# A change to a kernel

A Trainium2 kernel in raw Bass. Each change is traced through the code before it is run; then its result is given, and at the end why.

## The inputs

From the reference program:

~~~python
D_MODEL = 1024
BATCH = 1
SEQ = 256
DEPTH = 2
N_EVEN = (DEPTH + 1) // 2
N_ODD = DEPTH // 2
D_PLE = 256
D_FF = 4 * D_MODEL
DN_ALPHA = (2.0 * DEPTH) ** 0.25
DN_BETA = (8.0 * DEPTH) ** -0.25
LN_EPS = 1e-5
NEG = -1e30
A_HEADS = 4
A_DH = D_MODEL // 8
A_W = A_HEADS * A_DH
A_CONV = 4
A_CHUNK = 64
B_HEADS = 8
B_DH = 64
B_W = B_HEADS * B_DH
B_KV = 2
B_HPG = B_HEADS // B_KV
B_KVW = B_KV * B_DH
B_CMP_LEN = 32
B_CMP_STRIDE = 16
B_CMP_HID = 128
B_SEL_BLK = 64
B_SEL_N = 16
B_WIN = 512
B_QBLK = 64
C_HEADS = 8
C_DN = 128
C_DR = 64
C_DV = 128
C_QL = 512
C_KVL = 256
C_IDX_HEADS = 8
C_IDX_DH = 64
C_IDX_DR = 32
C_TOPK = 256
C_QBLK = 128
ROPE_BASE = 10000.0
EVEN_SIZES = (A_W, A_W, A_W, A_W, A_HEADS, A_HEADS, B_W, B_KVW, B_KVW, B_KVW, B_KVW, B_KVW, B_KVW, 3 * B_HEADS)
ODD_SIZES = (C_QL, C_KVL, C_DR, C_IDX_DH, C_IDX_HEADS)
N_MIXERS = 4
GROUP_W = D_MODEL // N_MIXERS
HEAD_DIM = 64
N_HEADS = GROUP_W // HEAD_DIM
D_FF_2 = 2816
FFN_RESID = 0.5
SC_WIDTH = 3
def setup_inputs(seed=0):
    out = dict(first_inputs(seed))
    for name, value in second_inputs(seed + 1).items():
        if name != "x":
            out[name + "_2"] = value
    return out
def setup_inputs(seed=0):
    import zlib
    import numpy as np
    out = dict(_drawn_inputs(seed))
    spreads = {}
    factors = {'e_a_i_b': 8.0,
     'e_a_norm': 7.669,
     'e_b_cmp_pos': 5.885,
     'e_b_g_b': 8.0,
     'o_q_norm': 6.538,
     'o_kv_norm': 8.0,
     'o_ik_g': 6.574,
     'o_ik_b': 7.288}
    for name, (base, spread) in spreads.items():
        noise = np.random.default_rng([zlib.crc32(name.encode()), seed]).standard_normal(out[name].shape)
        drawn = base * np.exp(spread * noise) if base else spread * noise
        out[name] = __import__('jax').numpy.asarray(drawn.astype(out[name].dtype))
    for name, factor in factors.items():
        out[name] = (out[name] * factor).astype(out[name].dtype)
    return out
~~~

## The kernel

This version passes the check below. Parts that the changes do not touch are left out, as marked.

~~~python
from contextlib import ExitStack
import numpy as np
from concourse import mybir
F32 = mybir.dt.float32
I32 = mybir.dt.int32
ALU = mybir.AluOpType
ACT = mybir.ActivationFunctionType
AX_X = mybir.AxisListType.X
P = 128
T = 256
D = 1024
KD = D // P
# ... lines 13 to 19 left out
PROJ2 = 21
# ... lines 21 to 23 left out
UNITS2 = 2 * 3 * FF2 + PROJ2 + KD
# ... lines 25 to 28 left out
FFN_UNITS = (EVEN_UNITS, EVEN_UNITS + TAIL_UNITS + ODD_UNITS,
             *(FIRST_UNITS + l * UNITS2 + n * (3 * FF2 + PROJ2 + KD) for l in range(LAYERS) for n in range(2)))
SCW, CMW = 3, 31
# ... lines 32 to 59 left out
OWN_TAPS, PRODUCTS = 16, 4
ADDED = 2 * CMW - OWN_TAPS
# ... lines 62 to 64 left out
    at, out = 0, {}
# ... lines 66 to 72 left out
PER_LAYER = {"unit": UNITS2, "proj": PROJ2, "even": (PROJ2 + 1) // 2, "odd": PROJ2 // 2}
# ... lines 74 to 78 left out
    def mark(self, label):
        assert self.labels[self.marked % len(self.labels)] == label, (self.labels[self.marked % len(self.labels)], label)
        self.marked += 1
        return self.sem, 1
    def at(self, label, layer=0):
        return self.sem, self.labels.index(label) + 1 + layer * len(self.labels)
class Walk:
# ... lines 86 to 88 left out
    def value(self, what, more=0):
        return self.n[what] + more
# ... lines 91 to 94 left out
class Core:
    def __init__(self, nc, ctx):
# ... lines 97 to 101 left out
        self.sq = self.tiles("sq", KD)
        self.tmp = self.tiles("tmp", KD)
        self.cat = self.tiles("cat", KD)
        self.spare = self.sb("spare", 1)
        self.std = self.tiles("std", 2)
# ... lines 107 to 115 left out
        self.even_out = self.sem("even_out")
        self.odd_out = self.sem("odd_out")
# ... lines 118 to 142 left out
        self.h_sums = flat(self.sq).rearrange("p (s k c) -> p s k c", s=4, k=4)
        self.x_sums = flat(self.cat).rearrange("p (b s c) -> p b s c", b=HELD, s=4)
        self.silu = [flat(self.hid), flat(self.hid_act)]
        self.shared, self.upper, self.lower = flat(self.hid), flat(self.hid_act), flat(self.rstd)
        self.copied = flat(self.std)
# ... lines 148 to 153 left out
    def bank(self, i, width=T):
        return self.psum[:, i, :].rearrange("p (n t) -> p n t", t=width)
# ... lines 156 to 158 left out
    def eps(self, value):
        a = COLC["eps"][0] + EPS[value]
# ... lines 161 to 163 left out
        self.ap, self.at, self.top = ap, 0, 0
# ... lines 165 to 260 left out
class Ffn:
    def __init__(self, n):
        before = [self.shape(i) for i in range(n)]
        self.gated, self.tiles, self.ins, self.pairs, self.jobs, self.downs = self.shape(n)
        self.n, self.units, self.lead = n, FFN_UNITS[n], LEADS[n]
        self.lead0 = sum(LEADS[:n])
        self.hid0 = sum(x[1] for x in before)
        self.job0 = sum(x[4] + x[5] for x in before)
        self.own = 0 if self.lead else 1
        self.pool0 = sum(x == 0 for x in LEADS[:n])
        self.dve0 = self.job0 - self.pool0
        self.down0 = sum(x[5] for x in before)
        self.pair0 = sum(x[3] for x in before)
        self.silu0 = sum(x[3] for x in before if x[0])
# ... lines 275 to 322 left out
def pe_ffn(k, b, pe, w, fn, n_in, n_out, early, src, turn_out=True, freed=None):
# ... lines 324 to 415 left out
        bank, lhs, rhs = {
            1: (4, f1[:, low], a[:, 0:512]), 2: (0, f2[:, low], c[:, 0:512]), 3: (1, x[:, 3, :], c[:, 512:1024]),
            4: (2, f2[:, high], s[:, 3, :]), 5: (6, x[:, 0, :], s[:, 0, :]), 6: (5, x[:, 1, :], s[:, 1, :]),
            7: (3, x[:, 2, :], s[:, 2, :])}[name]
# ... lines 420 to 476 left out
    for p in last_pairs:
        if p == fn.downs - 1 and turn_out:
# ... lines 479 to 560 left out
    at = 6 * fn.n
# ... lines 562 to 577 left out
def pool_inner_sums(k, b, pool, fn, between=None):
    low, high = half(0), half(1)
    for p in range(fn.downs):
# ... lines 581 to 591 left out
        if between is not None and p in (HELD, HELD + 2):
            between((p - HELD) // 2)
# ... lines 594 to 599 left out
    for tt in range(2):
# ... lines 601 to 617 left out
def act_half_square(k, s, act, tt, src, scale, eps, done=None):
# ... lines 619 to 654 left out
    for tt in range(2):
# ... lines 656 to 690 left out
def dve_rms_gained(k, s, dve, g, n, tt, gain, turning=None):
# ... lines 692 to 703 left out
class Second:
    def __init__(self, k, arena):
# ... lines 706 to 712 left out
        self.zd = tiles(2)
# ... lines 714 to 718 left out
        self.na = tiles(2)
        self.w1, self.nw, self.u = tiles(2), tiles(2), tiles(2)
        self.run, self.run_before, self.e_inv, self.e_before = self.w1, self.nw, self.u, self.na
# ... lines 722 to 724 left out
        self.at, self.rt, self.bt, self.kt = tiles(2), tiles(2), tiles(2), tiles(2)
        self.v_tok, self.a_tok = tiles(2), tiles(2)
        self.b_tok, self.k_tok = tiles(2), tiles(2)
# ... lines 728 to 731 left out
        self.m = [chunked(k.sq, i) for i in range(4)] + [chunked(k.tmp, i) for i in range(2)] + whole[0:2]
# ... lines 733 to 738 left out
        self.on_stats = [small[:, 64 * i + 24:64 * i + 32].rearrange("p (h c) -> p h c", h=4) for i in range(2)]
        self.on_std = [small[:, 64 * i + 32:64 * i + 36] for i in range(2)]
# ... lines 741 to 743 left out
        self.vsq, self.vc = k.hid, k.hid_act
        self.t2, self.vn = k.cat[:, 4:6, :], k.cat[:, 6:8, :]
# ... lines 746 to 754 left out
        self.squares = k.sq[:, 0:4, :].rearrange("p n t -> p (n t)")
        self.scaled = k.sq[:, 4:8, :].rearrange("p n t -> p (n t)")
        self.y_std, self.x_half, self.x_new, self.x_std = (sem(f"residual_{n}") for n in (
            "std", "new_half", "new", "new_std"))
        self.y_squared, self.y_gained = sem("rows_half_squared"), sem("rows_half_gained")
        self.y = self.z[:, 4:8, :].rearrange("p n t -> p (n t)")
        self.gain_loaded = sem("post_gain_loaded")
        self.padded = sem("zeros_written")
        self.params = sem("params_loaded")
        tt = lambda *names: [f"{n}.{i}" for n in names for i in range(2)]
# ... lines 765 to 779 stand in the diff
        a, b = COL2[name]
        return self.par[:, a:b] if i is None else self.par[:, a + i:a + i + n]
def matrix(h, tt):
    return h % 2 * 4 + h // 2 * 2 + tt
def head_rows(h):
# ... lines 785 to 791 stand in the diff
    def carry():
        return mm(k.psum[0:HEAD, 7, 511:512], k.c("ones")[:, 0:HEAD], k.c("ones")[:, 0:1])
    def at(steps, label):
        return steps.at(label, l)
    def mm(out, lhsT, rhs, start=True, stop=True):
        return pe.matmul(out, lhsT, rhs, start=start, stop=stop, skip_group_check=True)
    def channel_sums(name, what, buf, bank):
        if what == "sq":
            pe.wait_ge(*at(s.act, f"{name}.sq"))
        for i in range(2):
            last = mm(k.bank(bank)[:, 0, :], k.c("ones"), buf[:, i, :], i == 0, i == 1)
        last.then_inc(*s.pe.mark(f"{name}.{what}"))
    for l in range(LAYERS):
# ... lines 805 to 821 left out
        def tile_half(n, part):
            if part == 0:
                free = n - 4 if n < 12 else n - 2
                pe.wait_ge(k.even_out if n % 2 == 0 else k.odd_out,
                           w.value("even" if n % 2 == 0 else "odd", free // 2 + 1))
# ... lines 827 to 874 left out
        pe.wait_ge(k.odd_out, w.value("odd", 6))
        pe.wait_ge(k.even_out, w.value("even", 7))
        channel_sums("vn", "sum", s.z[:, 10:12, :], 5)
# ... lines 878 to 882 left out
        pe.wait_ge(*at(s.dve, "vn.xc"))
        chunk_pairs("ak", (4, 5), s.kt, s.at)
        pe.wait_ge(*at(s.dve, "rkr"))
        mm(k.psum[:, 1, :], k.c("block64"), s.rkr.rearrange("p n t -> p (n t)")).then_inc(*s.pe.mark("bonus"))
# ... lines 887 to 890 left out
        prod("n1", 0, m[2], s.n[0])
        tile_half(15, 0)
        pe.wait_ge(*at(s.dve, "ak"))
        channel_sums("vn", "sq", s.vsq, 5)
# ... lines 895 to 897 left out
        pe.wait_ge(*at(s.dve, "n1"))
        prod("n2", 3, m[0], s.n[1])
        tile_half(16, 0)
        pe.wait_ge(*at(s.act, "p8"))
        pe.wait_ge(*at(s.dve, "n2"))
        prod("n3", 0, m[2], s.n[0])
        tile_half(16, 1)
        pe.wait_ge(*at(s.dve, "vn"))
        for c in range(2):
            for i in range(2):
                last = pe.transpose(k.bank(4, P)[:, c * 2 + i, :], s.vn[:, i, c * P:c * P + P], k.c("ident"))
        last.then_inc(*s.pe.mark("v_norm_tok"))
        pe.wait_ge(*at(s.dve, "n3"))
# ... lines 911 to 915 left out
        token_pairs("rb", (0, 1), s.bt, s.rt)
# ... lines 917 to 919 left out
        token_pairs("rk", (4, 5), s.kt, s.rt)
        tile_half(17, 1)
        pe.wait_ge(*at(s.act, "far"))
        prod("x1", 2, m[3], s.n[1])
        tile_half(18, 0)
        pe.wait_ge(*at(s.dve, "rb.1"))
        turn(s.at, 1, "a_tok")
        turn(s.pc[:, 4:6, :], 3, "v_tok")
        pe.wait_ge(*at(s.dve, "x1"))
        prod("x2", 0, m[3], s.n[0])
        pe.wait_ge(*at(s.dve, "rk.1"))
        turn(s.bt, 4, "b_tok")
        turn(s.kt, 5, "k_tok")
        tile_half(18, 1)
        pe.wait_ge(*at(s.act, "a_tok"))
        for i in range(2):
            for c in range(2):
                out = k.bank(1)[:, i, c * P:c * P + P]
                mm(out, k.c("headsel")[0:4, i * P:i * P + P], s.p("sg_b")[0:4, :], True, False)
                for h in (2 * i, 2 * i + 1):
                    rows, _ = head_rows(h)
                    last = mm(k.bank(1)[rows, i, c * P:c * P + P], s.vn_tok[:, c, h * HEAD:h * HEAD + HEAD],
                              s.sg_wt[:, h * P:h * P + P], False, True)
# ... lines 943 to 948 stand in the diff
        for h in range(4):
            rows, i = head_rows(h)
            for tt in range(2):
                for n, c in enumerate(chunks):
                    last = mm(k.bank(2 + n, CHUNK)[rows, 2 * i + tt, :], s.a_tok[c, tt, h * HEAD:h * HEAD + HEAD],
                              s.n[0][c, matrix(h, tt), :])
        last.then_inc(*s.pe.mark("na"))
        pe.wait_ge(*at(s.act, "b_tok"))
        for tt in range(2):
            for h in range(4):
                for c in chunks:
                    last = mm(k.bank(4)[c, tt, h * HEAD:h * HEAD + HEAD], m[5][c, matrix(h, tt), :],
                              s.v_tok[c, tt, h * HEAD:h * HEAD + HEAD])
        last.then_inc(*s.pe.mark("w1"))
        tile_half(19, 1)
        pe.wait_ge(*at(s.act, "k_tok"))
        pe.wait_ge(*at(s.dve, "w1"))
        for tt in range(2):
            for h in range(4):
                for c in chunks:
                    last = mm(k.bank(5)[c, tt, h * HEAD:h * HEAD + HEAD], s.n[0][c, matrix(h, tt), :],
# ... lines 970 to 977 stand in the diff
                assert i == OUT_ROWS[len(rows_of)]
                rows_of[i] = pe_take(k, pe, w)
            last = mm(k.psum[:, 2 * tt + b, :], k.cat[:, i, half(tt)], rows_of[i][:, b * 512:b * 512 + 512],
                      i == OUT_ROWS[0], i == OUT_ROWS[-1])
            if tt == 0 and len(rows_of) == 1 and b == 0:
                pe_hand_back(k, w, last)
            if tt == 1 and b == 0 and i != OUT_ROWS[0]:
                pe_hand_back(k, w, last, 1)
            return last
        def out_row(i, tt):
            out_part(i, tt, 0)
            return out_part(i, tt, 1)
        def chunk_rows(c):
            return slice(CHUNK * (c % 2), CHUNK * (c % 2) + CHUNK), c // 2
        def before_chunk(c):
# ... lines 993 to 995 left out
            for h in range(4):
                rows, i = head_rows(h)
                last = mm(k.psum[tok, 4 + h % 2, i * HEAD:i * HEAD + HEAD], s.na[rows, i, c * CHUNK:c * CHUNK + CHUNK],
                          s.state[rows, c, i, :])
            last.then_inc(*s.pe.mark(f"u{c}"))
        def state_growth(c):
            tok, tt = chunk_rows(c)
            carry()
            for h in range(4):
                rows, i = head_rows(h)
                cols = slice(h * HEAD, h * HEAD + HEAD)
                out = k.psum[rows, 7, i * HEAD:i * HEAD + HEAD]
# ... lines 1008 to 1014 stand in the diff
                at_bank, d = bank + h % 2, slice(i * HEAD, i * HEAD + HEAD)
                mm(k.psum[:, at_bank, d], m[6][:, matrix(h, tt), :], s.u[:, tt, cols], True, False)
                mm(k.psum[:, at_bank, d], m[7][:, matrix(h, tt), :], s.v_tok[:, tt, cols], False, False)
                for c in (2 * tt, 2 * tt + 1):
# ... lines 1019 to 1024 stand in the diff
            for i in range(2):
                last = pe.transpose(k.bank(6, P)[:, i, :], s.on_tok[:, tt, i * P:i * P + P], k.c("ident"))
            last.then_inc(*s.pe.mark(f"on_turned.{tt}"))
        pe.wait_ge(*at(s.dve, "nw"))
        pe.wait_ge(k.odd_out, w.value("odd", PROJ2 // 2))
        state_growth(0)
        tile_half(20, 1)
        w.n["even"] += (PROJ2 + 1) // 2
# ... lines 1033 to 1061 stand in the diff
        w.owed += len(OUT_ROWS)
        out_row(2, 1)
        turn_out(1)
        for i in (3, 0, 1, 6, 7):
            out_row(i, 1)
        pe_turn_h(k, pe, g + 1, 0, k.h_tok)
        pe.wait_ge(*at(s.dve, "yc.1"))
        out_row(4, 1)
        out_row(5, 1).then_inc(k.y_done, 1)
# ... lines 1071 to 1077 left out
def second_scalar(k, s, act, w):
    def at(steps, label):
        return steps.at(label, l)
    def square(name):
        act.wait_ge(*at(s.dve, f"{name}.xc"))
        act.activation(s.vsq, s.vc, ACT.Square).then_inc(*s.act.mark(f"{name}.sq"))
    def deviation(name, bank):
        act.wait_ge(*at(s.pe, f"{name}.sq"))
        act.activation(k.std[:, 0, :], k.bank(bank)[:, 0, :], ACT.Sqrt, bias=k.eps(LN_EPS),
                       scale=1.0 / T).then_inc(*s.act.mark(f"{name}.std"))
    def products(first, last):
        for t in range(first, last):
            tile, j = (0, t) if t < CMW else (1, t - CMW + OWN_TAPS)
            out = s.product[:, t % PRODUCTS, :]
            if t == 0:
                act.wait_ge(*at(s.pool, "zs0"))
                act.activation(s.zd[:, 0, :], s.zs[:, 0, 0:T], ACT.Identity, bias=s.p("cm_conv_b", 0),
                               scale=s.p("cm_conv_w", 0)).then_inc(s.product_ready, 1)
                continue
            if t == CMW:
                act.wait_ge(*at(s.dve, "zs1"))
            if t > PRODUCTS:
                act.wait_ge(s.product_added, l * (ADDED - 1) + t - PRODUCTS)
            act.activation(out, s.zs[:, tile, j:j + T], ACT.Identity,
                           scale=s.p("cm_conv_w", tile * CMW + j)).then_inc(s.product_ready, 1)
# ... lines 1103 to 1106 left out
    for l in range(LAYERS):
# ... lines 1108 to 1110 left out
        def tiles_out(first, last):
            for n in range(first, last, 2):
                act.wait_ge(k.proj_ready, w.value("proj", n + 1))
                act.activation(proj2_out(s, n), k.bank(second_bank(n))[:, 0, :], ACT.Copy).then_inc(k.even_out, 1)
        def sigmoid_out(n, out):
            act.wait_ge(k.proj_ready, w.value("proj", n + 1))
            act.activation(out, k.bank(second_bank(n))[:, 0, :], ACT.Sigmoid).then_inc(k.even_out, 1)
# ... lines 1118 to 1125 left out
            act.activation(s.a[:, i, :], k.bank(1)[:, i, :], ACT.Sigmoid, bias=s.p("rk_a0", i))
        act.activation(s.g, k.bank(2), ACT.Copy).then_inc(*s.act.mark("gates"))
        act.wait_ge(*at(s.pe, "kk_sum"))
        act.activation(k.std, k.bank(3), ACT.Sqrt).then_inc(*s.act.mark("kk_std"))
        act.wait_ge(*at(s.dve, "run"))
        act.activation(s.e, s.run, ACT.Exp, scale=-DECAY)
        act.activation(s.e_inv, s.run, ACT.Exp, scale=DECAY)
        act.activation(s.e_before, s.run_before, ACT.Exp, scale=-DECAY).then_inc(*s.act.mark("decays"))
# ... lines 1134 to 1165 stand in the diff
        act.activation(na[:, 1], k.bank(3, CHUNK)[:, 0:4, :], ACT.Copy).then_inc(*s.act.mark("na"))
        act.wait_ge(*at(s.dve, "bonus"))
        for i in range(2):
            last = act.activation(s.g[:, i, :], s.g[:, i, :], ACT.Identity, scale=s.p("rk_ln_w", i))
        last.then_inc(*s.act.mark("gain_g"))
        tiles_out(20, PROJ2)
        act.wait_ge(k.odd_out, w.value("odd", PROJ2 // 2))
# ... lines 1173 to 1179 stand in the diff
            act.wait_ge(*at(s.dve, f"on_stats.{tt}"))
            act.activation(s.on_std[tt], s.on_stats[tt][:, :, 1], ACT.Sqrt, bias=k.eps(GN_EPS)).then_inc(
                *s.act.mark(f"on_std.{tt}"))
        act_boundary(k, s, act, 3 * l + 1, "ffn2_pre_g", False)
        act_ffn(k, s, act, Ffn(3 + 2 * l))
        if l < LAYERS - 1:
            act.wait_ge(s.params, (l + 2) * 16)
        act_boundary(k, s, act, 3 * l + 2, "ffn1_pre_g" if l < LAYERS - 1 else None, True, Ffn(3 + 2 * l))
def second_vector(k, s, dve, w):
    def at(steps, label):
        return steps.at(label, l)
    def centre(name, src, bank):
        dve.wait_ge(*at(s.pe, f"{name}.sum"))
        dve.scalar_tensor_tensor(s.vc, bc(k.bank(bank)[:, 0, :], 2), -1.0 / T, src, ALU.mult, ALU.add).then_inc(
            *s.dve.mark(f"{name}.xc"))
    def scaled(name, gain, bias):
        dve.wait_ge(*at(s.act, f"{name}.std"))
        dve.reciprocal(k.rstd[:, 0, :], k.std[:, 0, :])
# ... lines 1198 to 1201 left out
        for i in range(2):
            last = dve.tensor_scalar(s.vn[:, i, :], s.t2[:, i, :], s.p(bias, i), None, ALU.add)
        last.then_inc(*s.dve.mark(name))
    def out_stats(tt, bank):
# ... lines 1206 to 1209 left out
        for h in range(4):
            last = dve.bn_aggr(s.on_stats[tt][:, h, :], s.on_parts[tt][:, h, :])
        last.then_inc(*s.dve.mark(f"on_stats.{tt}"))
    def head_out(bank, h):
        return k.psum[:, bank + h % 2, h // 2 * HEAD:h // 2 * HEAD + HEAD]
    def out_normed(tt, bank):
        dve.wait_ge(*at(s.act, f"on_std.{tt}"))
        dve.reciprocal(s.on_rstd[tt], s.on_std[tt])
        dve.drain()
        for h in range(4):
            last = dve.tensor_scalar(s.on_tok[:, tt, h * HEAD:h * HEAD + HEAD], head_out(bank, h),
                                     s.on_stats[tt][:, h, 0:1], s.on_rstd[tt][:, h:h + 1], ALU.subtract, ALU.mult)
        last.then_inc(*s.dve.mark(f"on.{tt}"))
    def out_gated(tt):
        out = k.cat[:, 4:6, half(tt)]
        dve.wait_ge(*at(s.act, "gain_g"))
        dve.wait_ge(*at(s.pe, f"on_turned.{tt}"))
        dve.tensor_tensor(out, k.bank(6, P)[:, 0:2, :], s.g[:, :, half(tt)], ALU.mult)
        dve.drain()
        dve.tensor_tensor(out, out, s.rkr[:, :, half(tt)], ALU.add).then_inc(*s.dve.mark(f"yc.{tt}"))
# ... lines 1230 to 1233 left out
    for l in range(LAYERS):
# ... lines 1235 to 1240 left out
        def tiles_out(first, last):
            for n in range(first, last, 2):
                dve.wait_ge(k.proj_ready, w.value("proj", n + 1))
                dve.tensor_copy(proj2_out(s, n), k.bank(second_bank(n))[:, 0, :]).then_inc(k.odd_out, 1)
        tiles_out(1, 7)
        dve.drain()
        dve.wait_ge(k.even_out, w.value("even", 4))
        now, before = s.pc_raw[:, :, 1:T + 1], s.pc_raw[:, :, 0:T]
# ... lines 1249 to 1262 left out
        dve.wait_ge(k.even_out, w.value("even", 5))
        dve.tensor_tensor(s.zs[:, 1, CMW - 1:], s.z[:, 1, :], s.sz[:, 1, :], ALU.mult).then_inc(*s.dve.mark("zs1"))
        tiles_out(9, 11)
        def taps(first, last):
            for j in range(first, last):
                weight, src, out = s.p("cm_conv_w", CMW + j), s.zs[:, 1, j:j + T], s.zd[:, 1, :]
                dve.drain()
                if j == 0:
                    ins = dve.tensor_scalar(out, src, weight, s.p("cm_conv_b", 1), ALU.mult, ALU.add)
                else:
                    ins = dve.scalar_tensor_tensor(out, src, weight, out, ALU.mult, ALU.add)
            return ins
# ... lines 1275 to 1284 left out
        dve.tensor_scalar(k.rstd, k.std, 1e-12, None, ALU.max)
# ... lines 1286 to 1292 left out
        dve.wait_ge(*at(s.act, "decays"))
        dve.scalar_tensor_tensor(s.at, s.kk, -1.0, s.e_before, ALU.mult, ALU.mult)
        dve.tensor_tensor(s.kt, s.kp, s.e_inv, ALU.mult)
        dve.tensor_tensor(s.rt, s.pc[:, 0:2, :], s.e, ALU.mult)
        dve.drain()
        dve.tensor_tensor(s.bt, s.a, s.e_inv, ALU.mult).then_inc(*s.dve.mark("decayed"))
        for i in range(2):
# ... lines 1300 to 1305 stand in the diff
            dve.tensor_tensor(out.rearrange("p (b q) t -> p b q t", b=2),
                              k.psum[:, first:first + step + 1:step, 0:4 * CHUNK].rearrange("p b (q t) -> p b q t", t=CHUNK),
                              k.c(mask).unsqueeze(1).unsqueeze(1).to_broadcast([P, 2, 4, CHUNK]),
                              ALU.mult).then_inc(*s.dve.mark(mark))
        def masked_tokens(label, banks, out, mask):
            for n in range(2):
                dve.wait_ge(*at(s.pe, f"{label}.{n}"))
# ... lines 1313 to 1317 left out
            dve.tensor_tensor(out, k.bank(bank, CHUNK), other, ALU.add).then_inc(*s.dve.mark(label))
        masked("before", 0, 1, m[1], "near_st", "before")
        masked("before_ts", 2, 1, m[0], "near_ts", "before_ts")
        dve.drain()
        dve.tensor_tensor(s.n[0], m[1], bc(k.c("ident64"), 8), ALU.add).then_inc(*s.dve.mark("n0"))
        masked("before", 0, 1, m[4], "far_st", "far_st")
        tiles_out(13, 15)
# ... lines 1325 to 1332 stand in the diff
        dve.drain()
        for i in range(2):
# ... lines 1335 to 1354 stand in the diff
        dve.wait_ge(*at(s.pe, "nw"))
        dve.tensor_copy(s.nw, k.bank(5)).then_inc(*s.dve.mark("nw"))
        dve.drain()
        dve.tensor_copy(s.u[0:CHUNK, 0, :], s.nw[0:CHUNK, 0, :])
        by_parity = lambda x: x.rearrange("p (i g d) -> p g i d", i=2, g=2)
        def u_chunk(c):
            tok, tt = slice(CHUNK * (c % 2), CHUNK * (c % 2) + CHUNK), c // 2
            dve.wait_ge(*at(s.pe, f"u{c}"))
            dve.tensor_tensor(by_parity(s.u[tok, tt, :]), k.psum[tok, 4:6, 0:P].rearrange("p g (i d) -> p g i d", i=2),
                              by_parity(s.nw[tok, tt, :]), ALU.add).then_inc(*s.dve.mark(f"u{c}"))
        def state_after(c):
            end = c * CHUNK + CHUNK - 1
            dve.wait_ge(*at(s.pe, f"s{c}"))
            grown = k.psum[:, 7, 0:P].rearrange("p (t i) -> p t i", t=2)
            if c > 0:
                for i in range(2):
                    dve.tensor_tensor(s.grown[:, i, 0:HEAD], grown[:, i, :], s.state[:, c, i, :], ALU.add)
                dve.drain()
            for i in range(2):
                last = dve.tensor_scalar(s.state[:, c + 1, i, :], s.grown[:, i, 0:HEAD] if c else grown[:, i, :],
# ... lines 1375 to 1393 stand in the diff
        dve_boundary(k, s, dve, 3 * l + 1, "ffn2_pre_g", lambda: out_gated(1))
        dve_ffn(k, s, dve, Ffn(3 + 2 * l), border(1, l, 1))
        if l < LAYERS - 1:
            dve.wait_ge(s.params, (l + 2) * 16)
        dve_boundary(k, s, dve, 3 * l + 2, "ffn1_pre_g" if l < LAYERS - 1 else None, None, Ffn(3 + 2 * l))
def second_pool(k, s, pool, w, params, gains):
    def at(steps, label):
        return steps.at(label, l)
    def conv(src, weights, taps, out, tiles):
        for i in range(tiles):
            pool.tensor_scalar(out[:, i, :], src[:, i, 0:T], s.p(weights, i * taps), None, ALU.mult)
            for j in range(1, taps):
                pool.tensor_scalar(s.pool_t[:, j % 2, :], src[:, i, j:j + T], s.p(weights, i * taps + j), None,
# ... lines 1407 to 1413 left out
    for l in range(LAYERS):
# ... lines 1415 to 1422 left out
        pool.wait_ge(k.odd_out, w.value("odd", 5))
        pool.wait_ge(k.even_out, w.value("even", 6))
# ... lines 1425 to 1428 left out
        def add_products(first, last):
            for t in range(first, last):
                tile = int(t >= CMW)
                pool.wait_ge(s.product_ready, l * ADDED + t + 1)
                pool.drain()
                pool.tensor_tensor(s.zd[:, tile, :], s.zd[:, tile, :], s.product[:, t % PRODUCTS, :], ALU.add).then_inc(
                    s.product_added, 1)
# ... lines 1436 to 1445 stand in the diff
        pool.drain()
        pool.tensor_tensor(k.cat[:, 0:2, :], k.cat[:, 0:2, :], s.z[:, 8:10, :], ALU.mult).then_inc(
            *s.pool.mark("ya"))
        pool.wait_ge(*at(s.pe, "out.1"))
        pool_first_sums(k, s, pool, Ffn(3 + 2 * l))
        pool.wait_ge(s.x_new, 2 * (3 * l + 2) + 2)
        load_gain(3 * l + 2)
# ... lines 1453 to 1457 left out
class First:
    def __init__(self, k, arena):
# ... lines 1460 to 1474 left out
        self.gate, self.gate_tok = a.tiles(2, 24), k.std[:, 0, 0:16].rearrange("p (t c) -> p t c", t=2)
# ... lines 1476 to 1496 left out
        a.at = both
# ... lines 1498 to 1513 left out
        a.at = max(a.at, a.top)
# ... lines 1515 to 1517 left out
        a.at = both
# ... lines 1519 to 1524 left out
        self.sig = k.sq.rearrange("p k t -> p (k t)").rearrange("p (n c) -> p n c", n=2)
# ... lines 1526 to 1534 left out
        self.pe = Steps(sem("even_products"),
                        "gates gates_turned v c_tok rows0 rows1 s0 s1 num0 num1 rows2 rows3 s2 s3 num2 num3 "
# ... lines 1537 to 1547 left out
        self.oact = Steps(sem("odd_activations"), [
            "std", "ik_std", *[f"r{h}" for h in range(8)], "swapped", "turned", *[f"absorbed{h}" for h in range(8)],
# ... lines 1550 to 1557 left out
def pe_next_tile(k, pe, w):
    t = w.n["proj"]
    if t >= 4:
        pe.wait_ge(k.even_out if t % 2 == 0 else k.odd_out, (t - 4) // 2 + 1)
    w.n["proj"] += 1
    return k.bank(4 + t % 4)[:, 0, :]
def pe_tiles(k, pe, w, tiles):
# ... lines 1565 to 1567 left out
    for products in tiles:
        out = pe_next_tile(k, pe, w)
        for i, (part, rhs) in enumerate(products):
            last = pe.matmul(out, unit[:, part, :], rhs, start=(i == 0), stop=(i == len(products) - 1),
                             skip_group_check=True)
            if i == 0 and w.owed and len(products) > 1:
# ... lines 1574 to 1582 left out
def copy_tile(k, eng, w, t, out):
    eng.wait_ge(k.proj_ready, t + 1)
    src = k.bank(tile_bank(t))[:, 0, :]
    if t % 2 == 0:
        eng.activation(out, src, ACT.Copy).then_inc(k.even_out, 1)
    else:
        eng.tensor_copy(out, src).then_inc(k.odd_out, 1)
# ... lines 1590 to 1599 left out
        self.k, self.f, self.before, self.branches, self.scale = k, f, before, branches, scale
# ... lines 1601 to 1650 left out
    def dve_prob(self, dve, u, tt, gate=None):
# ... lines 1652 to 1668 left out
def out_projected(k, pe, w, n):
    pe_staggered_rows(k, pe, w, lambda i: k.cat[:, i, :], n,
                      lambda tt: pe_turn_h(k, pe, n, 0, k.h_tok) if tt else None)
def even_tensor(k, f, pe, w):
    def mm(out, lhsT, rhs, start=True, stop=True):
        return pe.matmul(out, lhsT, rhs, start=start, stop=stop, skip_group_check=True)
    def tile():
        t = w.n["proj"]
        if t >= 4:
            last_there = t - 4 if t < 8 else t - 2
            pe.wait_ge(k.even_out if t % 2 == 0 else k.odd_out, last_there // 2 + 1)
        w.n["proj"] += 1
        pe_columns(k, pe, w, k.bank(tile_bank(t))[:, 0, :], k.h).then_inc(k.proj_ready, 1)
    def open_tile():
        t = w.n["proj"]
        if t >= 4:
            last_there = t - 4 if t < 8 else t - 2
            pe.wait_ge(k.even_out if t % 2 == 0 else k.odd_out, last_there // 2 + 1)
        w.n["proj"] += 1
# ... lines 1688 to 1701 left out
    for tt in range(2):
# ... lines 1703 to 1705 left out
        for tt in range(2):
# ... lines 1707 to 1741 left out
        for tt in range(2):
# ... lines 1743 to 1788 left out
        for tt in range(2):
# ... lines 1790 to 1803 left out
        for tt in range(2):
# ... lines 1805 to 1807 left out
    pe.wait_ge(k.even_out, 8)
    pe.wait_ge(k.odd_out, 8)
    for tt in range(2):
# ... lines 1811 to 1819 left out
        for tt in range(2):
# ... lines 1821 to 1848 left out
    def gate_part(t, part):
        if part == 0:
            if t >= 18:
                pe.wait_ge(k.even_out if t % 2 == 0 else k.odd_out, (t - 2) // 2 + 1)
# ... lines 1853 to 1857 left out
        if part == 1:
            last.then_inc(k.proj_ready, 1)
            w.owed += 1
            w.n["proj"] += 1
    out_rows = []
    def first_row(i):
# ... lines 1864 to 1868 left out
        for b in range(2):
            last = mm(k.psum[:, b, :], k.cat[:, i, half(0)], out_rows[i][:, b * 512:b * 512 + 512], i == 0, i == KD - 1)
# ... lines 1871 to 1893 left out
    for i in range(KD):
# ... lines 1895 to 1898 left out
        for b in range(2):
            last = mm(k.psum[:, 2 + b, :], k.cat[:, i, half(1)], out_rows[i][:, b * 512:b * 512 + 512], i == 0,
# ... lines 1901 to 1904 left out
def even_scalar(k, f, act, w):
# ... lines 1906 to 1973 left out
    for i in range(16 + 2):
# ... lines 1975 to 1983 left out
        if i == 8:
            act.wait_ge(k.odd_out, 10)
            act.activation(f.o, f.o, ACT.Sigmoid).then_inc(*f.act.mark("sig"))
def even_vector(k, f, dve, w):
# ... lines 1988 to 1994 left out
    def taps(first):
        dve.wait_ge(k.even_out, first // 2 + 1)
        for j in range(A_CONV):
            dve.drain()
            for i in (first, first + 1):
                weight = f.p("conv_w", i * A_CONV + j)
                src = f.qk_raw[:, i, j:j + T]
                if j == 0:
                    last = dve.tensor_scalar(f.qk[:, i, :], src, weight, None, ALU.mult)
                else:
                    last = dve.scalar_tensor_tensor(f.qk[:, i, :], src, weight, f.qk[:, i, :], ALU.mult, ALU.add)
        return last
# ... lines 2007 to 2010 left out
    taps(0)
    taps(2)
    copy(5)
    taps(4)
    copy(7)
    taps(6).then_inc(*f.dve.mark("conv"))
# ... lines 2017 to 2030 left out
    for tt in range(2):
# ... lines 2032 to 2044 left out
        for tt in range(2):
            dve.bn_stats(f.num_parts[:, h, tt, :], f.num[:, h, tt, 0:P])
        dve.drain()
        for tt in range(2):
# ... lines 2049 to 2053 left out
    dve.wait_ge(k.even_out, 5)
# ... lines 2055 to 2096 left out
        for tt in range(2):
# ... lines 2098 to 2145 left out
    def out(tt):
        dve.wait_ge(f.att_out, 8 * tt + 8)
        dve.tensor_copy(k.cat[:, 4:8, half(tt)], k.bank(NSA_OUT[tt], P)).then_inc(*f.dve.mark(f"out{tt}"))
# ... lines 2149 to 2167 left out
def even_pool(k, f, pool):
    pool.wait_ge(k.even_out, 5)
    pool.wait_ge(k.odd_out, 5)
# ... lines 2171 to 2174 left out
    for tt in range(2):
        pool.tensor_tensor(k.cat[:, 0:4, half(tt)], f.hs[:, :, half(tt)], f.o[:, :, half(tt)], ALU.mult).then_inc(
# ... lines 2177 to 2188 left out
def odd_tensor(k, f, pe, w):
# ... lines 2190 to 2204 left out
        for tt in range(2):
            mm(k.psum[:, 0, tt * 8:tt * 8 + 8], k.h[:, i, half(tt)], wt[:, i, 0:8], i + tt == 0, i == KD - 1)
    w.owed += 2
    def out_of_psum(tiles):
        pe.wait_ge(k.even_out, (EVEN_TILES + tiles) // 2)
        pe.wait_ge(k.odd_out, (EVEN_TILES + tiles) // 2)
    out_of_psum(6)
    wt = pe_take(k, pe, w, P)
    for part in range(2):
        out = pe_next_tile(k, pe, w)
        for i in range(4):
# ... lines 2216 to 2220 left out
            mm(k.psum[:, 0, 16 + part:17 + part], k.sq[:, i, half(part)], k.c("ones")[:, 0:1], i == 0, i == 3)
    w.owed += 1
    for i in range(2):
        last = mm(k.bank(1)[:, 0, :], k.c("ones"), k.sq[:, 4 + i, :], i == 0, i == 1)
# ... lines 2225 to 2238 left out
    pe.wait_ge(k.odd_out, (EVEN_TILES + 8) // 2)
# ... lines 2240 to 2242 left out
    mm(k.bank(3)[:, 0, :], k.c("block64"), k.sq[:, 6, :]).then_inc(*f.ope.mark("ik_ss"))
    queries(1)
    out_of_psum(12)
    pe.wait_ge(*f.oact.at("std"))
# ... lines 2247 to 2258 left out
    for tt in range(2):
# ... lines 2260 to 2311 left out
    def row(i, tt):
# ... lines 2313 to 2316 left out
        for b in range(2):
            last = mm(k.psum[:, 2 * tt + b, :], k.cat[:, i, half(tt)], out_rows[i][:, b * 512:b * 512 + 512], i == 0,
# ... lines 2319 to 2343 left out
def odd_scalar(k, f, act, w):
    def copy(t):
        copy_tile(k, act, w, EVEN_TILES + t, odd_tile_out(f, t))
    for t in (0, 2, 4):
        act.wait_ge(k.proj_ready, EVEN_TILES + t + 1)
        src = k.bank(4 + t % 4)[:, 0, :]
        act.activation(k.sq[:, t, :], src, ACT.Square)
        act.activation(odd_tile_out(f, t), src, ACT.Identity, scale=f.p("q_norm", t) if t < 4 else 1.0).then_inc(
            k.even_out, 1)
# ... lines 2353 to 2356 left out
    act.activation(k.std[:, 0, :], k.bank(1)[:, 0, :], ACT.Sqrt, bias=k.eps(LN_EPS), scale=1.0 / 256).then_inc(
        *f.oact.mark("std"))
# ... lines 2359 to 2398 left out
def odd_vector(k, f, dve, w):
    def copy(t):
        copy_tile(k, dve, w, EVEN_TILES + t, odd_tile_out(f, t))
    for t in (1, 3, 5):
# ... lines 2403 to 2406 left out
        last = dve.tensor_tensor(k.sq[:, t, :], out, out, ALU.mult)
# ... lines 2408 to 2410 left out
        last.then_inc(k.odd_out, 1)
# ... lines 2412 to 2416 left out
    dve.tensor_tensor(k.sq[:, 6, :], f.ikc[:, 0, :], f.ikc[:, 0, :], ALU.mult).then_inc(*f.odve.mark("ik_sq"))
    dve.wait_ge(*f.oact.at("std"))
    dve.reciprocal(k.rstd[:, 0, :], k.std[:, 0, :])
    dve.reciprocal(f.q_std, f.q_std)
    dve.drain()
    for tt in range(2):
# ... lines 2423 to 2437 left out
    dve.wait_ge(k.even_out, (EVEN_TILES + 12) // 2)
# ... lines 2439 to 2448 left out
        for tt, cols in enumerate((slice(0, P), slice(P, 3 * P))):
# ... lines 2450 to 2464 left out
        for tt, cols in enumerate((slice(0, P), slice(P, 3 * P))):
            dve.max(f.top[:, tt, :], src[:, cols])
        dve.drain()
        for tt, cols in enumerate((slice(0, P), slice(P, 3 * P))):
# ... lines 2469 to 2478 left out
    def up(n):
        tt, group = divmod(n, 2)
        dve.wait_ge(*f.ope.at(f"up{n}"))
        dve.tensor_copy(k.cat[:, 4 * group:4 * group + 4, half(tt)], k.bank(7, P)).then_inc(*f.odve.mark(f"up{n}"))
# ... lines 2483 to 2494 left out
def odd_pool(k, f, pool):
    pool.wait_ge(*f.oact.at("swapped"))
    pool.wait_ge(k.odd_out, (EVEN_TILES + 16) // 2)
# ... lines 2498 to 2530 left out
        for tt in range(2):
# ... lines 2532 to 2549 left out
        for tt in range(2):
# ... lines 2551 to 2574 left out
    for tt in range(2):
# ... lines 2576 to 2612 left out
        for tt in range(2):
# ... lines 2614 to 2649 left out
    for tt in range(2):
# ... lines 2651 to 2664 left out
def tail_pool(k, f, s, pool, layer, rows, params):
# ... lines 2666 to 2681 left out
    def between(tt):
# ... lines 2683 to 2686 left out
    pool_inner_sums(k, f, pool, Ffn(layer), between)
    for tt in range(2):
        residual(LN2, tt)
def build(nc, x, x_tok, consts, weights, params1, rows1, positions, params2, gains2, out):
    with ExitStack() as ctx:
# ... lines 2692 to 2697 left out
        def between(w):
            w.n["proj"] = EVEN_TILES + ODD_TILES
            w.n["even"] = w.n["odd"] = w.n["proj"] // 2
# ... lines 2701 to 2719 left out
        def _(pe):
# ... lines 2721 to 2726 left out
            between(w)
            second_tensor(k, s, pe, w)
        @block.scalar
        def _(act):
# ... lines 2731 to 2735 left out
            between(w)
            second_scalar(k, s, act, w)
        @block.vector
        def _(dve):
# ... lines 2740 to 2745 left out
            between(w)
            second_vector(k, s, dve, w)
        @block.gpsimd
        def _(pool):
# ... lines 2750 to 2754 left out
            between(w)
            second_pool(k, s, pool, w, params2, gains2)
def constants():
# ... lines 2758 to 2766 left out
    chunked = lambda a: np.concatenate([a[n * CHUNK:(n + 1) * CHUNK, n * CHUNK:(n + 1) * CHUNK] for n in range(2)])
# ... lines 2768 to 2795 left out
    put("inv_freq", np.stack([inv(64)[r % 32], np.where(r < 32, inv(32)[r % 16], 0)], axis=1))
    a = COLC["eps"][0]
    for value, j in EPS.items():
        c[:, a + j] = value
# ... lines 2800 to 2808 left out
def ffn_units(ins, down, lead):
    ins, d = [units_in(a) for a in ins], down.reshape(-1, P, UNIT)
    out = [a[f] for f in range(lead) for a in ins]
    out += [a[f + i] for f in range(lead, len(d), 2) for a in ins for i in range(2)]
    return out + list(d)
def second_units(v, l):
    w_in = v["w_in"][l]
# ... lines 2816 to 2822 stand in the diff
    units += ffn_units([v["ffn2_w_gate"][l], v["ffn2_w_up"][l]], v["ffn2_w_down"][l], LEADS[3 + 2 * l])
    units += [np.zeros((P, UNIT), np.float32)] * PAD2
    assert len(units) == UNITS2
    return units
def second_params(v, l):
    out = np.zeros((P, NCOL2), np.float32)
    for name, _ in VEC2:
        a, b = COL2[name]
        if name == "lora_up":
            out[:, a:b] = np.concatenate([v["rk_w_up"][l], v["rk_a_up"][l], v["rk_g_up"][l]], axis=0)
# ... lines 2833 to 2846 left out
def first_units(v):
    sizes = (512, 512, 512, 512, 4, 4, 512, 128, 128, 128, 128, 128, 128, 24)
    aq, ak, av, ao, ai, af, bq, kc, vc, ks, vs, kw, vw, bg = np.split(v["e_w_in"][0], np.cumsum(sizes)[:-1], axis=1)
    perm = np.concatenate([np.arange(HEAD) + (g * 4 + j) * HEAD for j in range(4) for g in range(2)])
    gates = np.zeros((D, P), np.float32)
    gates[:, 0:24], gates[:, 24:28], gates[:, 28:32] = bg, ai, af
    units = [*units_in(aq), *units_in(ak), *units_in(gates), *square_units(av, 512)]
    queries = units_in(bq[:, perm])
    units += [*units_in(np.concatenate([kc, vc, ks, kw], axis=1)), *queries[0:2]]
    for j in range(2):
        units += [queries[2 + j], *square_units(v["e_b_cmp_w1"][0, j], P)]
    units += [*square_units(np.concatenate([vs, vw], axis=1), 256), *units_in(ao)]
    w_out = v["e_w_out"][0]
    units += list(np.concatenate([w_out[0:512], w_out[512:][perm]], axis=0).reshape(KD, P, UNIT))
    units += first_tail_units(v, 0)
    cq, ckv, kr, ik, iw = np.split(v["o_w_in"][0], [512, 768, 832, 896], axis=1)
    units += list(units_in(np.concatenate([cq, ckv, kr, kr, ik, ik], axis=1)))
# ... lines 2864 to 2881 left out
def first_params(v):
# ... lines 2883 to 2887 left out
    put("g_b", np.concatenate([v["e_b_g_b"][0], v["e_a_i_b"][0], v["e_a_f_b"][0]]), slice(0, 1))
# ... lines 2889 to 2894 left out
    for name in ("ln1_g", "ln1_b", "ln2_g", "ln2_b"):
        put(name, np.concatenate([channels(v[name][l]) for l in range(LAYERS)], axis=1))
# ... lines 2897 to 2921 left out
~~~

## The check

Each version is built for the chip and then run in the instruction-level simulator with its race detector on. The run must end, and the outputs must be finite and agree with the reference within bounds. A version can fail by a data race, a semaphore race, a deadlock, NaN or inf, wrong values, a read of memory that it has not written, or a refusal by the build. The simulator fills memory that was never written with NaN and refuses most reads of bytes that still belong to an earlier tile.

## Change 1, to the kernel above

~~~diff
--- before.py
+++ after.py
@@ -765,15 +765,15 @@
         self.pe = Steps(sem("mixer_products"), [
             "lora", "kk_sum", "before", "before_ts", "vn.sum", "p2", "p2t", "ak", "bonus", "p4", "p4t", "n1", "vn.sq",
             "p8", "n2", "n3", "v_norm_tok", "nd", *tt("rb"), "far", *tt("rk"), "x1", "a_tok", "v_tok", "x2", "b_tok",
-            "k_tok", "spatial", "x3", "na", "w1", "nw", "zn.sum",
-            "s0", "u1", "zn.sq", "s1", "u2", "out.0", "s2", "u3", "on_turned.0", "out.1", "on_turned.1"])
+            "k_tok", "spatial", "x3", "zn.sum", "na", "w1", "nw", "zn.sq",
+            "s0", "u1", "s1", "u2", "s2", "out.0", "u3", "on_turned.0", "out.1", "on_turned.1"])
         self.act = Steps(sem("mixer_activations"), [
             "lora", "gates", "kk_std", "decays", "p2", "vn.sq", "p4", "p4t", "vn.std", "p8", "nd", "v_norm_tok", "far",
             "a_tok", "v_tok", "b_tok", "k_tok", "na", "gain_g", "zn.sq", "zn.std", "yd", "on_std.0", "on_std.1"])
         self.dve = Steps(sem("mixer_elementwise"), [
             "lora_in", "kk_sq", "zs1", "run", "decayed", "rkr", "before", "before_ts", "n0", "far_st", "vn.xc", "p2t",
-            "ak", "n1", "bonus", "n2", "vn", "n3", *tt("rb"), *tt("rk"), "taps", "x1", "x2", "yb", "x3", "w1", "nw",
-            "zn.xc", "s0", "u1", "s1", "u2", "zn", "on_stats.0", "s2", "on.0", "u3", "yc.0", "on_stats.1", "on.1", "yc.1"])
+            "ak", "n1", "bonus", "n2", "taps", "vn", "n3", *tt("rb"), *tt("rk"), "x1", "x2", "x3", "zn.xc", "w1", "nw",
+            "s0", "yb", "u1", "s1", "u2", "s2", "zn", "u3", "on_stats.0", "on.0", "yc.0", "on_stats.1", "on.1", "yc.1"])
         self.pool = Steps(sem("mixer_convolutions"), "zs0 ya")
         self.product_ready, self.product_added = sem("tap_products_ready"), sem("tap_products_added")
     def p(self, name, i=None, n=1):
@@ -785,7 +785,7 @@
     return slice(HEAD * (h % 2), HEAD * (h % 2) + HEAD), h // 2
 def second_bank(n):
     return 4 + n % 4 if n < 12 else 6 + n % 2
-PROJ_Z = {7: 1, 9: 0, 11: 10, 12: 11, 13: 12, 14: 13, 15: 4, 16: 5, 17: 6, 18: 7, 19: 8, 20: 9}
+PROJ_Z = {7: 1, 9: 0, 11: 10, 12: 11, 13: 4, 14: 5, 15: 6, 16: 7, 17: 8, 18: 9, 19: 12, 20: 13}
 def proj2_out(s, n):
     return s.pc_raw[:, n, 1:T + 1] if n < 7 else s.z[:, PROJ_Z[n], :]
 def second_tensor(k, s, pe, w):
@@ -943,6 +943,8 @@
         last.then_inc(*s.pe.mark("spatial"))
         pe.wait_ge(*at(s.dve, "x2"))
         prod("x3", 2, m[3], m[1])
+        pe.wait_ge(s.product_added, (l + 1) * (ADDED - 1))
+        channel_sums("zn", "sum", s.zd, 0)
         tile_half(19, 0)
         pe.wait_ge(*at(s.act, "v_tok"))
         pe.wait_ge(*at(s.dve, "x3"))
@@ -970,8 +972,7 @@
                               s.w1[c, tt, h * HEAD:h * HEAD + HEAD])
         last.then_inc(*s.pe.mark("nw"))
         tile_half(20, 0)
-        pe.wait_ge(s.product_added, (l + 1) * (ADDED - 1))
-        channel_sums("zn", "sum", s.zd, 4)
+        channel_sums("zn", "sq", s.vsq, 0)
         rows_of = {}
         def out_part(i, tt, b):
             if i not in rows_of:
@@ -1008,7 +1009,8 @@
                 mm(out, s.k_tok[tok, tt, cols], s.v_tok[tok, tt, cols], True, False)
                 last = mm(out, s.b_tok[tok, tt, cols], (s.nw if c == 0 else s.u)[tok, tt, cols], False, True)
             last.then_inc(*s.pe.mark(f"s{c}"))
-        def token_out(tt, bank):
+        def token_out(tt, bank, between):
+            between = iter(between)
             for h in (0, 2, 1, 3):
                 rows, i = head_rows(h)
                 cols = slice(h * HEAD, h * HEAD + HEAD)
@@ -1019,6 +1021,8 @@
                     if c > 0:
                         last = mm(k.psum[chunk_rows(c)[0], at_bank, d], s.rt[rows, i, c * CHUNK:c * CHUNK + CHUNK],
                                   s.state[rows, c, i, :], False, c == 2 * tt + 1)
+                if h != 3:
+                    next(between)()
             last.then_inc(*s.pe.mark(f"out.{tt}"))
         def turn_out(tt):
             pe.wait_ge(*at(s.dve, f"on.{tt}"))
@@ -1033,29 +1037,25 @@
         w.n["odd"] += PROJ2 // 2
         pe.wait_ge(*at(s.act, "na"))
         before_chunk(1)
+        pe.wait_ge(*at(s.act, "zn.std"))
+        pe.wait_ge(*at(s.dve, "yb"))
         out_part(2, 0, 0)
-        pe.wait_ge(k.even_out, w.value("even"))
-        channel_sums("zn", "sq", s.vsq, 6)
         pe.wait_ge(*at(s.dve, "u1"))
         state_growth(1)
         out_part(2, 0, 1)
         out_part(3, 0, 0)
         before_chunk(2)
-        token_out(0, 2)
         out_part(3, 0, 1)
+        pe.wait_ge(*at(s.pool, "ya"))
+        out_part(0, 0, 0)
         pe.wait_ge(*at(s.dve, "u2"))
         state_growth(2)
-        pe.wait_ge(*at(s.pool, "ya"))
-        out_row(0, 0)
-        out_row(1, 0)
+        token_out(0, 2, (lambda: out_part(0, 0, 1), lambda: out_part(1, 0, 0), lambda: out_part(1, 0, 1)))
         before_chunk(3)
         pe.wait_ge(*at(s.act, "yd"))
-        out_part(6, 0, 0)
-        turn_out(0)
+        out_row(6, 0)
         pe.wait_ge(*at(s.dve, "u3"))
-        token_out(1, 4)
-        out_part(6, 0, 1)
-        out_row(7, 0)
+        token_out(1, 4, (lambda: out_part(7, 0, 0), lambda: turn_out(0), lambda: out_part(7, 0, 1)))
         pe.wait_ge(*at(s.dve, "yc.0"))
         out_row(4, 0)
         out_row(5, 0).then_inc(k.y_done, 1)
@@ -1134,32 +1134,29 @@
         sigmoid_out(10, s.sz[:, 0, :])
         products(0, 6)
         tiles_out(12, 14)
-        products(6, 12)
+        products(6, 14)
         copy_bank(2, flat(s.m[2]), "p2")
         square("vn")
         tiles_out(14, 16)
-        products(12, 15)
+        products(14, 20)
         copy_bank(2, flat(s.m[0]), "p4")
         copy_bank(3, flat(s.m[1]), "p4t")
-        products(15, 19)
+        products(20, 25)
         deviation("vn", 5)
         copy_bank(2, flat(s.m[2]), "p8")
-        products(19, 23)
+        products(25, 31)
         tiles_out(16, 18)
-        products(23, 26)
+        products(31, 36)
         copy_bank(2, flat(s.m[0]), "nd")
         copy_bank(4, flat(s.vn_tok), "v_norm_tok")
-        products(26, 30)
+        products(36, 42)
         copy_bank(3, flat(s.m[3]), "far")
-        products(30, 35)
+        products(42, ADDED)
         copy_bank(1, flat(s.a_tok), "a_tok")
         copy_bank(3, flat(s.v_tok), "v_tok")
-        products(35, 38)
         copy_bank(4, flat(s.b_tok), "b_tok")
         copy_bank(5, flat(s.k_tok), "k_tok")
-        products(38, 41)
         tiles_out(18, 20)
-        products(41, ADDED)
         act.wait_ge(*at(s.pe, "na"))
         na = s.na.rearrange("p i t -> p (i t)").rearrange("p (n c t) -> p c n t", c=2, t=CHUNK)
         act.activation(na[:, 0], k.bank(2, CHUNK)[:, 0:4, :], ACT.Copy)
@@ -1173,7 +1170,7 @@
         w.n["proj"] += PROJ2
         w.n["odd"] += PROJ2 // 2
         square("zn")
-        deviation("zn", 6)
+        deviation("zn", 0)
         act.wait_ge(*at(s.dve, "zn"))
         act.activation(k.cat[:, 6:8, :], s.vn, ACT.Silu).then_inc(*s.act.mark("yd"))
         for tt in range(2):
@@ -1300,6 +1297,7 @@
             last = dve.scalar_tensor_tensor(s.rkr[:, i, :], s.pc[:, i, :], s.p("rk_r_k", i), s.kp[:, i, :],
                                             ALU.mult, ALU.mult)
         last.then_inc(*s.dve.mark("rkr"))
+        taps(0, 3)
         m = s.m
         def masked(label, first, step, out, mask, mark):
             dve.wait_ge(*at(s.pe, label))
@@ -1325,8 +1323,9 @@
         centre("vn", s.z[:, 10:12, :], 5)
         dve.wait_ge(*at(s.pe, "p2t"))
         dve.tensor_copy(flat(m[3]), k.psum[:, 3, :]).then_inc(*s.dve.mark("p2t"))
+        taps(3, 6)
         masked("ak", 4, 1, m[5], "before_st", "ak")
-        taps(0, 2)
+        taps(6, 9)
         add("n1", 0, s.n[0], s.n[1])
         dve.wait_ge(*at(s.pe, "bonus"))
         dve.tensor_tensor(flat(s.rkr), k.psum[:, 1, :], flat(s.pc[:, 4:6, :]), ALU.mult)
@@ -1335,20 +1334,20 @@
             last = dve.scalar_tensor_tensor(s.rkr[:, i, :], s.rkr[:, i, :], s.p("rk_ln_b", i), s.g[:, i, :],
                                             ALU.add, ALU.mult)
         last.then_inc(*s.dve.mark("bonus"))
+        taps(9, 12)
         tiles_out(15, 17)
+        taps(12, 14)
         add("n2", 3, s.n[1], s.n[0])
+        taps(14, OWN_TAPS).then_inc(*s.dve.mark("taps"))
         scaled("vn", "sg_ln_w", "sg_ln_b")
         add("n3", 0, s.n[0], s.n[1])
-        taps(2, 6)
         masked_tokens("rb", (0, 1), m[6], "upto_st")
         masked_tokens("rk", (4, 5), m[7], "upto_st")
         tiles_out(17, 19)
-        taps(6, OWN_TAPS).then_inc(*s.dve.mark("taps"))
         add("x1", 2, s.n[1], s.n[0])
         add("x2", 0, s.n[1], m[1])
-        dve.wait_ge(*at(s.pe, "spatial"))
-        dve.tensor_tensor(k.cat[:, 2:4, :], s.z[:, 12:14, :], k.bank(1), ALU.mult).then_inc(*s.dve.mark("yb"))
         add("x3", 2, s.n[1], s.n[0])
+        centre("zn", s.zd, 0)
         dve.wait_ge(*at(s.pe, "w1"))
         dve.tensor_copy(s.w1, k.bank(4)).then_inc(*s.dve.mark("w1"))
         tiles_out(19, PROJ2)
@@ -1375,19 +1374,20 @@
                                          s.e[:, i, end:end + 1], None, ALU.mult)
             last.then_inc(*s.dve.mark(f"s{c}"))
             dve.drain()
-        centre("zn", s.zd, 4)
         state_after(0)
+        dve.wait_ge(k.even_out, w.value("even", (PROJ2 + 1) // 2))
+        w.n["proj"] += PROJ2
+        w.n["even"] += (PROJ2 + 1) // 2
+        dve.wait_ge(*at(s.pe, "spatial"))
+        dve.tensor_tensor(k.cat[:, 2:4, :], s.z[:, 12:14, :], k.bank(1), ALU.mult).then_inc(*s.dve.mark("yb"))
         u_chunk(1)
         state_after(1)
         u_chunk(2)
+        state_after(2)
         scaled("zn", "cm_ln_w", "cm_ln_b")
+        u_chunk(3)
         out_stats(0, 2)
-        dve.wait_ge(k.even_out, w.value("even", (PROJ2 + 1) // 2))
-        w.n["proj"] += PROJ2
-        w.n["even"] += (PROJ2 + 1) // 2
-        state_after(2)
         out_normed(0, 2)
-        u_chunk(3)
         out_gated(0)
         out_stats(1, 4)
         out_normed(1, 4)
@@ -1436,10 +1436,10 @@
         add_products(1, CMW)
         pool.wait_ge(*at(s.dve, "taps"))
         add_products(CMW, ADDED)
+        pool.wait_ge(k.even_out, w.value("even", 10))
+        pool.wait_ge(k.odd_out, w.value("odd", 9))
         w.n["even"] += (PROJ2 + 1) // 2
         w.n["odd"] += PROJ2 // 2
-        pool.wait_ge(k.even_out, w.value("even"))
-        pool.wait_ge(k.odd_out, w.value("odd"))
         pool.tensor_tensor(s.gx[:, :, SCW - 1:], s.z[:, 4:6, :], s.z[:, 6:8, :], ALU.mult)
         pool.drain()
         conv(s.gx, "sc_conv_w", SCW, k.cat, 2)
@@ -2816,7 +2816,7 @@
     a, b, c, d = np.split(w_in, [768, 1280, 2176], axis=1)
     gate_b, gate_c, xa = np.split(a, 3, axis=1)
     u, vv = np.split(b, 2, axis=1)
-    order = np.concatenate([c, *(d[:, i * P:i * P + P] for i in (1, 3, 0, 2)), vv, u, gate_c, xa, gate_b], axis=1)
+    order = np.concatenate([c, *(d[:, i * P:i * P + P] for i in (1, 3, 0, 2)), vv, gate_c, xa, gate_b, u], axis=1)
     units = ffn_units([v["ffn1_w_gate"][l], v["ffn1_w_up"][l]], v["ffn1_w_down"][l], LEADS[2 + 2 * l])
     rows = v["w_out"][l].reshape(KD, P, UNIT)
     units += list(units_in(order)) + [rows[i] for i in OUT_ROWS]
~~~

### Trace

1. The diff in order.
- Step labels: PE moves `zn.sum` before `na`, `zn.sq` before `s0`, `out.0` after `s2`. DVE moves `taps`, `zn.xc`, `yb`, `s2`, `zn`, `u3`.
- `PROJ_Z` and the column order in `second_units`: `u` moves from tiles 13,14 to 19,20.
- PE: `zn.sum` into bank 0 after `x3`; `zn.sq` into bank 0 after `tile_half(20, 0)`; `token_out` takes a `between` list; the places of the output-row parts and the waits change.
- Scalar: `products` ranges move earlier; `deviation("zn", 0)`.
- Vector: tap ranges, `centre("zn", s.zd, 0)`, `yb`, `state_after(2)` and `scaled("zn")` move.
- Pool: waits of 10 even and 9 odd tiles replace waits for all of them.

2. Weight order against `PROJ_Z`. The order is now c, d, vv, gate_c, xa, gate_b, u. Tiles 11,12 hold vv in z 10,11. Tiles 13,14 hold gate_c in z 4,5, tiles 15,16 hold xa in z 6,7, tiles 17,18 hold gate_b in z 8,9, and tiles 19,20 hold u in z 12,13. Each tensor lands in the z rows it had before. Some of the lines that give the arena aliases of z 4 to 7 are left out, so an earlier overwrite there cannot be judged.

3. Pool counts. Pool reads z 4 to 9, which are tiles 13 to 18. Even tiles 0,2,...,18 are 10 increments and odd tiles 1,...,17 are 9. `w.value("even", 10)` and `w.value("odd", 9)` match, and both are taken before `w.n` moves. This closes.

4. Does the product ring still turn? `ADDED` is 62 - 16 = 46, so there are 45 adds per layer. At t = 5 the scalar queue waits for 1 add, at t = 30 for 26. At t = 35 it waits for 31 adds, and the 31st (t = 31) needs the DVE `taps` mark. DVE reaches that mark after `n2`, which needs PE `n2` and tiles 15 and 16. Act supplies what those printed steps ask for (`p8`, `vn.sq`) before `products(31, 36)`. The last, t = 45, waits for 41 adds. No cycle appears in the printed lines.

5. Tap coverage on DVE: 0-3, 3-6, 6-9, 9-12, 12-14, 14-16. All 16 own taps occur once, each after a `dve.drain()`. The weights in `products` for tile 1 begin at j = 16. Complete.

6. `zn.sum` in bank 0. The last product there is `x2`. PE waits for DVE `x2`, the reader, before `x3`, so the reader is finished. `pe.wait_ge(s.product_added, (l + 1) * (ADDED - 1))` is 45 for layer 0, so `s.zd` is complete for tile 0, and for tile 1 through Pool's wait on `taps`. DVE `centre("zn", s.zd, 0)` waits for `zn.sum`. Its write to `s.vc` follows act's read for `vn`, since DVE waited for `vn.std` in `scaled("vn")`. Ordered.

7. Mark order against labels. DVE runs x1, x2, x3, zn.xc, w1, nw, s0, yb, u1, s1, u2, s2, zn, u3, on_stats.0, on.0, yc.0: equal to the list. PE runs x3, zn.sum, na, w1, nw, zn.sq, s0, u1, s1, u2, s2, out.0, u3, then on_turned.0 inside the second `token_out`, then out.1. `next(between)()` is called for h = 0, 2 and 1, three calls for three lambdas. The assertion in `mark` holds.

8. The new `zn.sq` place. PE now issues, in order: `tile_half(20, 0)`, `channel_sums("zn", "sq", s.vsq, 0)`, waits for DVE `nw` and `odd_out`, `state_growth(0)`, `tile_half(20, 1)`. `channel_sums` with "sq" begins with `pe.wait_ge(*at(s.act, "zn.sq"))`. When can act mark `zn.sq`? Act runs `na`, `gain_g`, `tiles_out(20, PROJ2)`, a wait on `odd_out`, then `square("zn")`. `tiles_out(20, 21)` makes one trip with n = 20: `act.wait_ge(k.proj_ready, w.value("proj", 21))`, all 21 tiles of this layer. `square("zn")` stands after it on the same in-order stream.

9. Who gives the 21st `proj_ready`? The body of `tile_half` after its part-0 wait is left out. The second half of tile 20's contraction is issued by `tile_half(20, 1)`, and act copies the whole bank 6 (`second_bank(20)` = 6 + 0) on that signal, so the increment belongs to the finished tile. The printed sibling `gate_part` does the same: `if part == 1: last.then_inc(k.proj_ready, 1)`. With tiles 0 to 19 done, the count is base + 20 while PE sits at the `zn.sq` wait.

10. Does another path release it? Act `zn.sq` has one marker, in `square`. The act count for that label cannot be reached by other marks, since `gain_g` is the last before it and later ones follow `square`. Before the change, `channel_sums("zn", "sq", ...)` came after `tile_half(20, 1)`, `before_chunk(1)` and a wait for all even tiles, which placed tile 20 ahead of it. That ordering is gone. PE waits for act `zn.sq`; act waits for tile 20's completion; tile 20's second half is behind PE's wait. The cycle holds on every schedule, in layer 0 already.

11. Could something else strike earlier? `yb` reads z 12,13 after `odd_out` and `even_out` cover tiles 19 and 20, and bank 1 is not rewritten until after PE's `yb` wait. Banks 2, 4 and 6 in the rearranged output section come after the stall. DVE also stalls at its full `even_out` wait, as a consequence. `state_after(0)` is itself starved because `s0` follows `zn.sq`.

12. Weighing. The sums, taps, column order and Pool counts close. The certain fault is the PE/act cycle around tile 20, met before any moved output access. The remaining doubt is the unseen end of `tile_half` and the arena aliases. The forecast is a deadlock.

Verdict before the run: it deadlocks (chance of passing: 5 in 100).

### Result

The version deadlocked.

~~~text
DeadlockException: Deadlock detected!
simulate(): machine quiescent with 16 timeline(s) still parked — deadlock:
  Core 0: PE waits for ACT, ACT waits for PE.
  The program has branches, so an instruction said to be still to come may never run.
  Core 0: PE is stuck at I-4540 (Matmult, kernel.py:797): mixer_activations (Sem175) is 19 and must be >= 20. ACT I-8908 (Activation, kernel.py:1083) would add 1, but comes 2 instructions after I-8905, where ACT is stuck; 28 more instructions would add to it.
  Core 0: ACT is stuck at I-8905 (Activation, kernel.py:1114): proj_ready (Sem115) is 64 and must be >= 65. PE I-4556 (Matmult, kernel.py:797) would add 1, but comes 15 instructions after I-4540, where PE is stuck; 21 more instructions would add to it.
  Core 0: SP is stuck at I-14788 (FusedRegOps, just before kernel.py:2714): ring_units_freed (Sem114) is 302 and must be >= 303. PE I-4567 (Matmult, kernel.py:797) would add 1, but comes 23 instructions after I-4540, where PE is stuck; 138 more 
~~~

## Trying a fix

Steps 8 to 10 found it: Sem175 at 19 is `gain_g`, 20 is `zn.sq`; ACT's 64 against 65 in `proj_ready` is tile 20. `square("zn")` must precede `tiles_out(20, PROJ2)`; this keeps PE's early sums. The SP line is cut, a consequence.

~~~diff
--- before.py
+++ after.py
@@ -1166,9 +1166,9 @@
             last = act.activation(s.g[:, i, :], s.g[:, i, :], ACT.Identity, scale=s.p("rk_ln_w", i))
         last.then_inc(*s.act.mark("gain_g"))
+        square("zn")
         tiles_out(20, PROJ2)
         act.wait_ge(k.odd_out, w.value("odd", PROJ2 // 2))
         w.n["proj"] += PROJ2
         w.n["odd"] += PROJ2 // 2
-        square("zn")
         deviation("zn", 0)
         act.wait_ge(*at(s.dve, "zn"))
~~~

`square("zn")` then needs only DVE `zn.xc`, which rests on PE `zn.sum`, both ahead of tile 20. Mark order stays `gain_g`, `zn.sq`, `zn.std`. `s.vsq` was last read by PE `vn.sq`, long finished. Bank 0 goes sum, centre, squares, deviation, then `out_part` after `zn.std`. The remaining risk is an unseen alias of `k.hid`, or a fault in the rearranged output section that never ran; neither shows in the printed lines. Chance of passing: 82 in 100.

The patched version passed the check.

The run confirms that the patch cures the fault; the patched version was not run on a chip. It takes back nothing of the change: the sums keep their early place, and ACT copies tile 20 after its square. The try's "must precede" is too strong: moving PE's `zn.sq` sums behind `tile_half(20, 1)`, with its label, would also break the cycle. Aliases of `k.hid` were not tested separately.

## Why change 1 failed

The rule that decides the case is that neither in-order stream passes an unmet wait, which the message and the code show. Before the change PE finished tile 20 and waited for all even tiles before the `zn.sq` sums, so ACT's late square was harmless. A chip would hang as well: the Trainium skill's page on debugging hangs names unsatisfiable semaphore waits as a usual cause.

The trace in hindsight. The trace's forecast was right, with the right cause. Steps 8 to 10 decided it. Step 9 rested on the left-out body of `tile_half`; the message confirms it. Its detail "act copies the whole bank 6" is false: `k.bank(second_bank(n))[:, 0, :]` is the first T = 256 of the bank's 512 fp32 columns, which is all of tile 20 but half of the bank. The argument does not depend on it.

Step 4 is false in "needs PE `n2` and tiles 15 and 16": `tiles_out(15, 17)` steps by 2 and takes tile 15 only. It also counts `p8` among what is asked for, but PE waits for `p8` after `prod("n2", ...)`.

Step 11 is false in "DVE also stalls at its full `even_out` wait": `state_after(0)` comes first, so DVE stops at `s0`.

The runs do not separately test the arena aliases left open in step 2; the patched version, which keeps the new `PROJ_Z`, passed.

To carry over. When a wait on another engine's result is moved ahead of other work in its own stream, check that the other engine's stream does not wait for that work, directly or through a third engine, before it produces the result. Matching label lists alone do not show this.
